# A change to a kernel

A Trainium2 kernel in raw Bass. Each change is traced through the code before it is run; then its result is given, and at the end why.

## The inputs

From the reference program:

~~~python
D_MODEL = 1024
BATCH = 1
SEQ = 128
DEPTH = 1
DEC_BATCH = 1
DEC_SEQ = 2048
PAST_LEN = 128
GRID_W = 64
D_HYENA = 512
D_RET = 512
N_RET_HEADS = 4
RET_HEAD_DIM = D_RET // N_RET_HEADS
RET_CHUNK = 128
SHORT_CONV = 3
FILTER_EMB = 33
FILTER_HIDDEN = 64
N_EXPERTS = 16
EC_CAPACITY_FACTOR = 2
D_EXPERT = 1024
ROPE_BASE = 10000.0
EPS = 1e-6
IN_COLS = 3 * D_HYENA + 4 * D_RET + 2 * D_MODEL
kernel_name = "hybrid_hyena_retention_ec_dit_step"
F32 = jnp.float32
~~~

The reference program's inputs, by name, type and shape:

~~~text
x_prompt: float32 [1, 128, 1024]
x_sample: float32 [1, 2048, 1024]
state_ret_fwd: float32 [1, 1, 4, 128, 128]
state_ret_bwd: float32 [1, 1, 4, 128, 128]
c: float32 [1, 1024]
c_ctx: float32 [1024]
w_mod: float32 [1, 1024, 6144]
b_mod: float32 [1, 6144]
norm1_g: float32 [1, 1024]
w_in: float32 [1, 1024, 5632]
hy_conv_w: float32 [1, 3, 1536]
hy_conv_b: float32 [1, 1536]
hy_f_w1: float32 [1, 33, 64]
hy_f_b1: float32 [1, 64]
hy_f_freq: float32 [1, 64]
hy_f_w2: float32 [1, 64, 64]
hy_f_b2: float32 [1, 64]
hy_f_w3: float32 [1, 64, 1024]
hy_decay: float32 [1, 1024]
hy_bias: float32 [1, 512]
ret_decay_fwd: float32 [1, 4]
ret_decay_bwd: float32 [1, 4]
ret_gn_g: float32 [1, 512]
w_hy_o: float32 [1, 512, 1024]
w_ret_o: float32 [1, 512, 1024]
w_out: float32 [1, 1024, 1024]
norm2_g: float32 [1, 1024]
w_router: float32 [1, 1024, 16]
w_e_gate: float32 [1, 16, 1024, 1024]
w_e_up: float32 [1, 16, 1024, 1024]
w_e_down: float32 [1, 16, 1024, 1024]
norm_f_g: float32 [1024]
~~~

## The kernel

This version passes the check below. Parts that the changes do not touch are left out, as marked.

~~~python
import numpy as np
import concourse.bass as bass
from concourse import mybir
from contextlib import ExitStack
F32 = mybir.dt.float32
I32 = mybir.dt.int32
BF16 = mybir.dt.bfloat16
F32R = mybir.dt.float32r
ALU = mybir.AluOpType
ACT = mybir.ActivationFunctionType
AX = mybir.AxisListType
P = 128
DM = 1024
KT = DM // P
LAT, CTX = 2048, 128
NLAT = LAT // P
NT = NLAT + 1
# ... lines 18 to 21 left out
NE, CAP, CCAP = 16, 2 * LAT // 16, 2 * CTX // 16
# ... lines 23 to 25 left out
EPS = 1e-6
# ... lines 27 to 29 left out
        self.sem = sem
        self.steps, self.k, self.next = list(steps), len(steps), 0
        assert len(set(self.steps)) == self.k
    def give(self, eng):
        eng.sem_inc(self.sem, 2 * self.k)
    def at(self, rnd, step):
        return (rnd + 2) * self.k + self.steps.index(step) + 1
    def inc(self, step):
        assert self.steps[self.next % self.k] == step, (self.steps[self.next % self.k], step)
        self.next += 1
        return self.sem, 1
# ... lines 41 to 55 left out
    sb = lambda n, sh, dt=F32: ctx.enter_context(nc.sbuf_tensor(f"{phase}_{n}", sh, dt))
    pb = lambda n, sh: ctx.enter_context(nc.psum_tensor(f"{phase}_{n}", sh, F32))
    def sem(n):
        s["own"].append(s["stack"].enter_context(nc.semaphore(f"{phase}_{n}")))
        return s["own"][-1]
# ... lines 61 to 64 left out
        for sem in each if isinstance(each, list) else [each]:
            sp.sem_inc(sem, HAD)
def retire(sp, s):
    for sem in s["last"]:
# ... lines 69 to 71 left out
def constants():
# ... lines 73 to 80 left out
    ahead, behind = (32 * j + n2).ravel().astype(f8), (LAT - 32 * j - n2).ravel().astype(f8)
# ... lines 82 to 92 left out
    n1, k1 = np.arange(P)[:, None], np.arange(K1)[None, :]
    ph = -2 * np.pi * n1 * (k1 + 0.5) / P
    f1 = np.stack([np.cos(ph), np.sin(ph)], axis=2).reshape(P, P)
# ... lines 96 to 116 left out
    n1, k1 = np.arange(K1)[None, :], np.arange(K1)[:, None]
# ... lines 118 to 127 left out
    pos = np.arange(LAT)
# ... lines 129 to 150 left out
def phase_filters(nc, d, s):
# ... lines 152 to 157 left out
    with ExitStack() as ctx:
        sb, pb, sem, counted = makers(nc, ctx, s, "filters")
# ... lines 160 to 165 left out
        parts = sb("parts", [P, 2, 512])
# ... lines 167 to 176 left out
        f1 = sb("f1", [P, 2, P])
# ... lines 178 to 205 left out
        with nc.Block() as block:
# ... lines 207 to 219 left out
                        sp.wait_ge(PM.sem, PM.at(t - WB, "parts"))
# ... lines 221 to 244 left out
                        sp.wait_ge(PM.sem, PM.at(9 if p == 7 else 10, "parts"))
# ... lines 246 to 250 left out
                        sp.wait_ge(PM.sem, PM.at(11, "parts"))
# ... lines 252 to 263 left out
            def _(pe):
                for steps in (PL, PM, PR, PT, PS):
                    steps.give(pe)
                def layer(n):
# ... lines 268 to 271 left out
                    w, src = (w1, zt) if n < 5 else (w2, hid1)
# ... lines 273 to 275 left out
                    pe.wait_ge(AM.sem, AM.at(t - 1, "parts"))
# ... lines 277 to 281 left out
                    pe.wait_ge(AM.sem, AM.at(t, "parts"))
                    pe.wait_ge(AR.sem, AR.at(t - 1, "row"))
                    pe.matmul(pmt[0:2, :], sel[:], parts[:, t % 2, :], start=True, stop=True).then_inc(*PR.inc("row"))
                def taps_mm(p):
                    if p >= 2:
                        pe.wait_ge(VT.sem, VT.at(2 * p - 3, "taps"))
                    to = pt[2 * (p % 2):2 * (p % 2) + 2]
# ... lines 289 to 379 left out
                    act.wait_ge(PM.sem, PM.at(t, "parts"))
# ... lines 381 to 424 left out
            def _(v):
# ... lines 426 to 447 left out
                def taps_of(t):
# ... lines 449 to 452 left out
                    src = pt[t % 4]
# ... lines 454 to 526 left out
    sb = lambda n, sh, dt=F32: ctx.enter_context(nc.sbuf_tensor(n, sh, dt))
    sem = lambda n: ctx.enter_context(nc.semaphore(n))
# ... lines 529 to 572 left out
def phase_tokens(nc, d, s):
    with ExitStack() as ctx:
        sb, pb, sem, counted = makers(nc, ctx, s, "tokens")
# ... lines 576 to 590 left out
        eps = sb("eps", [P, 1])
# ... lines 592 to 619 left out
        VF = counted("dve_front", ["rstd"] + [f"h{k}" for k in range(KT // 2, KT)] + ["low"])
# ... lines 621 to 954 left out
def phase_hyena_in(nc, d, s):
    GR = N2 // 4
    NB = len(COLUMNS)
    with ExitStack() as ctx:
        sb, pb, sem, counted = makers(nc, ctx, s, "hyin")
# ... lines 960 to 968 left out
        f1 = sb("f1u", [P, 2 * P])
# ... lines 970 to 986 left out
        AW, VW = (counted(f"{n}_w_hy", [f"w{m}" for m in range(3)]) for n in ("act", "dve"))
# ... lines 988 to 1006 left out
        with nc.Block() as block:
# ... lines 1008 to 1047 left out
            def _(pe):
# ... lines 1049 to 1076 left out
                for i in range(CB):
                    for m in range(3):
                        slot = (3 * i + m) % 2
                        pe.wait_ge(VW.sem, VW.at(i, f"w{m}"))
                        for b, (at, n) in enumerate(COLUMNS):
# ... lines 1082 to 1084 left out
                            to = pz[:, bank(i, m, b), 0:n]
# ... lines 1086 to 1099 left out
            def _(act):
# ... lines 1101 to 1103 left out
                def split(i, m):
                    slot = (3 * i + m) % 2
# ... lines 1106 to 1125 left out
                for m in range(len(PIECES)):
                    act.wait_ge(hld[m % 4], 16 * (m // 4 + 1))
                    src, at = piece(m)
# ... lines 1129 to 1155 left out
            def _(v):
# ... lines 1157 to 1159 left out
                def split(i, m):
                    slot = (3 * i + m) % 2
# ... lines 1162 to 1183 left out
                for m in range(len(PIECES)):
                    v.wait_ge(h_act, m + 1)
                    src, at = piece(m)
# ... lines 1187 to 1216 left out
def phase_middle(nc, d, s):
# ... lines 1218 to 1223 left out
    with ExitStack() as ctx:
        sb, pb, sem, counted = makers(nc, ctx, s, "middle")
# ... lines 1226 to 1255 left out
        eps = sb("eps5", [P, 1])
# ... lines 1257 to 1267 left out
        py, pcr, pcy = bank[:, 0:4, :], bank[:, 0:2, :], bank[:, 4, :]
# ... lines 1269 to 1286 left out
        VF = counted("dve_mask", ["p"])
# ... lines 1288 to 1454 left out
                        pe.wait_ge(AS.sem, AS.at(LASTP, "k1"))
# ... lines 1456 to 1652 left out
        sb, pb, sem, counted = makers(nc, ctx, s, "merge")
# ... lines 1654 to 1669 left out
        py = pb("py6", [P, 2, 2, 512])
# ... lines 1671 to 1920 left out
def phase_out(nc, d, s):
    LOOP = NLAT - 2
    with ExitStack() as ctx:
        sb, pb, sem, counted = makers(nc, ctx, s, "out")
# ... lines 1925 to 1938 left out
        ml = sb("mT_low", [P, 2, KT, P], F32R)
# ... lines 1940 to 1944 left out
        eps = sb("eps6", [P, 1])
# ... lines 1946 to 1962 left out
        AF, VF = counted("act_m", ["high"]), counted("dve_m", ["low"])
# ... lines 1964 to 1966 left out
        def slot(t, h):
            return 2 if isinstance(t, int) and t == NT - 1 else h
        with nc.Block() as block:
            @block.sync
            def _(sp):
# ... lines 1972 to 1979 left out
                def stores(t, h, k, more):
                    at, ahead = (t * P, (t + 2) * P) if isinstance(t, int) else (sp.snap(t * P), sp.snap((t + 2) * P))
# ... lines 1982 to 2021 left out
            def _(pe):
# ... lines 2023 to 2045 left out
                def parts(t, h):
                    pe.wait_ge(VB.sem, VB.at(t, "hT"))
                    pe.wait_ge(AB.sem, AB.at(t, "hT"))
                    pe.wait_ge(AR.sem, AR.at(t - 2, "ex"))
                    for q in range(KT):
                        c = 32 * (q % 4)
                        mm = pe.matmul(pr[c:c + 32, h, P:2 * P], wr[:, q, :], hT[:, h, q, :], start=(q < 4), stop=(q >= 4))
                    mm.then_inc(*PQ.inc("q"))
# ... lines 2054 to 2076 left out
            def _(act):
# ... lines 2078 to 2098 left out
                def parts(t, h):
                    act.wait_ge(PQ.sem, PQ.at(t, "q"))
                    act.activation(part[:, h, :], pr[:, h, P:2 * P], ACT.Copy).then_inc(*AQ.inc("q"))
# ... lines 2102 to 2133 left out
            def _(v):
# ... lines 2135 to 2138 left out
                def front(t, h):
                    v.wait_ge(AF.sem, AF.at(t, "high"))
                    v.tensor_tensor(ml[:, h].rearrange("p a b -> p (a b)"), mT[:, h].rearrange("p a b -> p (a b)"), mh[:, h].rearrange("p a b -> p (a b)").bitcast(F32),
                                    ALU.subtract).then_inc(*VF.inc("low"))
# ... lines 2143 to 2145 left out
                for j, (c, k) in enumerate(PIECES):
                    v.wait_ge(w_act, j + 1)
                    v.tensor_tensor(wl[:, k:k + 2, c:c + 512], w[:, k:k + 2, c:c + 512],
                                    wh[:, k:k + 2, c:c + 512].bitcast(F32), ALU.subtract).then_inc(w_dve, 1)
                front(1, 1)
                v.wait_ge(ldw, 16 * 9)
                v.scalar_tensor_tensor(scale[:], scale[:], 1.0, gn[:].unsqueeze(1).broadcast_to([P, 2, DM]),
                                       ALU.add, ALU.mult).then_inc(cv, 1)
                v.wait_ge(cv, 2)
                def total(t, h, k, n):
# ... lines 2156 to 2159 left out
                    v.tensor_tensor(x[:, h, :], x[:, h, :], t1[:], ALU.add).then_inc(*VA.inc("x"))
                def norm(t, h, k, n):
                    v.wait_ge(AB.sem, AB.at(t, "std"))
                    v.reciprocal(ssq[:, h:h + 1], ssq[:, h:h + 1]).then_inc(*VB.inc("rstd"))
                    if slot(t, h) < 2:
                        v.wait_ge(rst[h], 16 * k + HAD)
                    v.wait_ge(VB.sem, VB.at(t, "rstd"))
                    v.scalar_tensor_tensor(row[:, slot(t, h), 0:DM], x[:, h, :], ssq[:, h:h + 1], scale[:, n, :],
                                           ALU.mult, ALU.mult).then_inc(*VB.inc("h2a"))
                    v.wait_ge(VB.sem, VB.at(t, "h2a"))
                    v.tensor_tensor(row[:, slot(t, h), 0:DM], row[:, slot(t, h), 0:DM], shift[:, n, :], ALU.add).then_inc(*VB.inc("h2"))
# ... lines 2171 to 2177 left out
                def router(t, h):
# ... lines 2179 to 2184 left out
                    v.tensor_scalar(row[:, slot(t, h), DM:ROW], ex[:, h, :], sm[:, h:h + 1], None, ALU.mult)\
# ... lines 2186 to 2211 left out
SLOTS = CAP + CCAP
GROUPS = [(0, P), (P, P), (CAP, CCAP)]
STREAM = ["g0", "u0"] + sum([[f"g{f}", f"u{f}", f"d{f - 1}"] for f in range(1, KT)], []) + [f"d{KT - 1}"]
NS = len(STREAM)
LEAD = 2
RINGS = {"gu": 4, "d": 4}
STAGES = {"gu": 4, "d": KT}
CUT = DM // 4
def place(name):
    return ("d", int(name[1])) if name[0] == "d" else ("gu", 2 * int(name[1]) + (name[0] == "u"))
def named(kind, n):
    return f"d{n}" if kind == "d" else f"{'gu'[n % 2]}{n // 2}"
# ... lines 2224 to 2229 stand in the diff
        wh = {kind: sb(f"w_high_{kind}", [P, RINGS[kind], DM], F32R) for kind in RINGS}
        wl = {kind: sb(f"w_low_{kind}", [P, RINGS[kind], DM], F32R) for kind in RINGS}
        caps = sb("caps", [P, 2])
        lay = sb("pos_slot", [P, 5, P])
# ... lines 2234 to 2240 stand in the diff
        met = sb("met", [P, 2, 3])
        digit = sb("digit", [P, 2])
        step = sb("step", [P, 2], I32)
        band, seg_b = s["band"], s["seg"]
        few = sb("few", [P, CCAP])
        need = sb("need", [P, 2])
        ends = sb("ends", [P, 2], BF16)
        below = sb("below", [P, NLAT, CAP], BF16)
        below_c = sb("below_c", [P, CCAP], BF16)
        ones = sb("ones", [P, 1], BF16)
        ids = sb("ids", [P, 2, 3], I32)
        sids = sb("sids", [P, 2, 3], I32)
# ... lines 2253 to 2258 left out
        full_c = sb("full_context", [P, KT, CCAP])
# ... lines 2260 to 2266 left out
        rms = sb("final_rms", [P, NT + 3])
        eps = sb("final_eps", [P, 1])
        cid = sb("final_cid", [P, 1], I32)
        arr, prob, over, tie, scan = (ye[:].rearrange("p a b -> p (a b)")[:, 3 * P * n:3 * P * n + 3 * P]
# ... lines 2271 to 2276 left out
        pr, pi, pn = bank[:, 2:4, :], bank[:, 7, SLOTS:SLOTS + 8], bank[:, 6, 0:3]
        def first(n):
            at, m = GROUPS[n]
            return bank[:, 2 * n:2 * n + 2, :].rearrange("p a b -> p (a b)")[:, 0:KT * m].rearrange("p (k c) -> p k c", c=m)
        ldc, stored = sem("ld_c9"), sem("stored_by_out")
        ldb = s["ld_band"]
        rld = {kind: [sem(f"ld_raw_{kind}{j}") for j in range(STAGES[kind])] for kind in STAGES}
        ga, g0 = sem("gather"), [sem(f"gather_first{n}") for n in range(len(GROUPS))]
        sc = [sem(f"added{h}") for h in range(2)]
        pc = sem("pool_spare")
# ... lines 2287 to 2298 stand in the diff
        P0, A0, V0 = (counted(f"{n}_xT_first", [f"g{n}" for n in range(len(GROUPS))]) for n in ("pe", "act", "dve"))
        PD = counted("pe_dn", [f"d{n}" for n in range(4)])
        AW, VW = counted("act_high", STREAM), counted("dve_low", STREAM)
        AG = counted("act_g", [f"g{f}" for f in range(KT)])
        AX, VX = (counted(f"{n}_xT", [f"x{k}" for k in range(KT)]) for n in ("act", "dve"))
        VG = counted("dve_hid", [f"{n}{f}" for f in range(KT) for n in "mcl"])
        AH = counted("act_hid", [f"h{f}" for f in range(KT)])
        AC = counted("act_ctx", [f"c{j}" for j in range(4)])
        VM = counted("dve_below", [f"m{n}" for n in range(NLAT)] + ["mc"])
        VI = counted("dve_ids", ["i0", "i2"])
        VK = counted("dve_keep", ["s0", "s2", "v0", "v2"])
        VD = counted("dve_dn", [f"d{n}" for n in range(4)] + ["c"])
        LAST = NE - 1
        BATCHES = [(0, 5), (5, 9), (9, 14), (14, NT)]
# ... lines 2313 to 2318 left out
        AF = counted("act_final", [n for b, (t0, t1) in enumerate(BATCHES) for n in [f"sq{t}" for t in range(t0, t1)] + [f"std{b}"]] +
                     ["r0", "r1", "r2", "rstd"])
        VF = counted("dve_final", ["one", "eps", "cid"] + [n for b, (t0, t1) in enumerate(BATCHES)
                                                          for n in [f"inv{b}"] + [f"y{t}" for t in range(t0, t1)]] +
                     ["s0", "s1", "s2", "inv", "o0", "o1", "o2"])
        two = below[:].rearrange("p n c -> p (n c)").bitcast(F32)
        spots = [spot[:], two[:, 0:DM], two[:, DM:2 * DM]] + [xs[:, n, 0:DM] for n in range(3)] +                 [ye[:, n, :] for n in range(3)] + [raw["gu"][:, n, :] for n in range(3)]
        def turn_of(t):
            return SPOT[:t].count(SPOT[t])
# ... lines 2328 to 2331 left out
        def tile_out(t):
            return d["y_sample"][t * P:t * P + P, :] if t < NLAT else d["y_prompt"]
# ... lines 2334 to 2336 left out
        def ahead(e, at):
# ... lines 2338 to 2340 left out
        with nc.Block() as block:
            @block.sync
            def _(sp):
                for each, value in s["open"]:
                    sp.wait_ge(each, value)
                sp.sem_inc(stored, 1)
                for dst, src in ((caps[:], d["caps"]), (slot[:], d["slot"])):
                    sp.dma_start(dst, src).then_inc(ldc, 16)
# ... lines 2349 to 2351 left out
                def loads(e):
                    for at, name in enumerate(STREAM):
# ... lines 2354 to 2356 left out
                        sp.wait_ge(VW.sem, VW.at(r, freed))
# ... lines 2358 to 2366 left out
            def _(pe):
                for steps in (PW, PI, PX, PD, P0):
                    steps.give(pe)
                pe.sem_inc(PX.sem, KT)
                for steps in (QB, QC, Q1):
                    steps.give(pe)
                pe.wait_ge(R0.sem, R0.at(0, "as"))
                for n in range(3):
                    pe.transpose(pr[:, 0, P * n:P * n + P], arr[:, n, :], s["ident"][:])
                pe.transpose(pr[:, 0, 3 * P:4 * P], spread, s["ident"][:]).then_inc(*Q1.inc("prob"))
                for i in range(DIGITS):
                    pe.wait_ge(PB.sem, PB.at(i, "reach"))
                    for t in range(CCAP):
                        mm = pe.matmul(pn, seg_b[:, 0:P], reach[:, :, t], start=(t == 0), stop=(t == CCAP - 1))
# ... lines 2381 to 2389 stand in the diff
                    mm = pe.transpose(pr[:, 1, P * n:P * n + P], scan[:, n, :], s["ident"][:])
# ... lines 2391 to 2402 stand in the diff
                        mm = pe.transpose(to[:, at:at + m], xs[0:m, n, P * q:P * q + P], s["ident"][0:m, 0:m])
                    mm.then_inc(*PX.inc(f"x{q}"))
                def turn_next(e, q):
                    if q == 0:
                        pe.wait_ge(ga, e * 48)
                    if q or e > 1:
                        pe.wait_ge(VX.sem, VX.at(e, f"x{q - 1}") if q else VX.at(e - 1, f"x{KT - 1}"))
                    else:
                        pe.wait_ge(V0.sem, V0.at(0, "g2"))
                    turn(q, px)
                def column(e, h, f, name, to):
                    w = place(f"{name}{f}")[1] % RINGS["gu"]
                    high, low = wh["gu"], wl["gu"]
                    pe.wait_ge(VW.sem, VW.at(e, f"{name}{f}"))
                    for q in range(KT):
                        cut = slice(P * q, P * q + P)
                        mm = product(pe, to[:, 0:SLOTS], (high[:, w, cut], low[:, w, cut]), (xh[:, h, q, :], xl[:, h, q, :]),
                                     q == 0, q == KT - 1)
                    mm.then_inc(*PW.inc(f"{name}{f}"))
                def down(e, f):
# ... lines 2423 to 2425 left out
                    pe.wait_ge(VW.sem, VW.at(e, f"d{f}"))
                    pe.wait_ge(VG.sem, VG.at(e, f"l{f}"))
                    for n in range(4):
                        if first:
                            pe.wait_ge(VD.sem, VD.at(e - 1, f"d{n}"))
# ... lines 2431 to 2437 left out
                def down_context(e):
                    pe.wait_ge(AC.sem, AC.at(e - 1, "c3"))
                    for f in range(KT):
                        for c in range(4):
                            mm = pe.matmul(pcx[32 * c:32 * c + CCAP, 0:CUT], full_c[:, f, :], raw["d"][:, f, CUT * c:CUT * c + CUT],
# ... lines 2443 to 2447 left out
                for n, (at, m) in enumerate(GROUPS):
# ... lines 2449 to 2453 left out
                def body(e, h, k, one, two):
                    for f in range(KT):
                        if f == 0:
                            if e:
                                pe.wait_ge(VX.sem, VX.at(e, f"x{KT - 1}"))
                            else:
                                pe.wait_ge(V0.sem, V0.at(0, "g2"))
# ... lines 2461 to 2464 left out
                        pe.wait_ge(VG.sem, VG.at(e, f"c{f - 1}") if f else VG.at(e - 1, f"c{KT - 1}"))
# ... lines 2466 to 2470 left out
                    if two:
                        pe.wait_ge(VX.sem, VX.at(e + 1, f"x{KT - 1}"))
# ... lines 2473 to 2477 left out
            def _(act):
# ... lines 2479 to 2481 left out
                act.sem_inc(AX.sem, KT)
# ... lines 2483 to 2491 left out
                def splits(e, f, more):
                    for at in range(3 * f + LEAD, 3 * f + LEAD + 3):
                        if at < NS or more:
                            r, to = ahead(e, at)
                            yield r, to
                def turned(e, h, q, src):
                    act.wait_ge(PX.sem, PX.at(e, f"x{q}"))
                    act.activation(xh[:, h, q, :], src[:, 0:SLOTS], ACT.Copy).then_inc(*AX.inc(f"x{q}"))
                def squares(t0, t1):
                    for t in range(t0, t1):
# ... lines 2502 to 2504 left out
                        act.activation(junk[:], spots[SPOT[t]], ACT.Square, scale=DM ** -0.5, accum_out=rms[:, t:t + 1])\
                           .then_inc(*AF.inc(f"sq{t}"))
                        for b, (t0, t1) in enumerate(BATCHES):
                            if t == t1 - 1:
                                roots(b)
                def roots(b):
                    t0, t1 = BATCHES[b]
                    act.wait_ge(AF.sem, AF.at(0, f"sq{t1 - 1}"))
                    act.wait_ge(VF.sem, VF.at(0, "eps"))
                    act.activation(rms[:, t0:t1], rms[:, t0:t1], ACT.Sqrt, bias=eps[:]).then_inc(*AF.inc(f"std{b}"))
                for at in range(LEAD):
                    split(0, at)
                for n, (at, m) in enumerate(GROUPS):
                    act.wait_ge(P0.sem, P0.at(0, f"g{n}"))
                    act.activation(xh[:, 0, :, at:at + m], first(n), ACT.Copy).then_inc(*A0.inc(f"g{n}"))
                def body(e, h, k, one, two):
                    act.activation(warm[:], s["ident"][:, 0:1], ACT.Silu)
                    for f in range(KT):
                        todo = list(splits(e, f, one))
                        for r, to in todo[0:2]:
                            split(r, to)
                        act.wait_ge(PW.sem, PW.at(e, f"g{f}"))
                        act.wait_ge(VG.sem, VG.at(e, f"c{f - 1}") if f else VG.at(e - 1, f"c{KT - 1}"))
                        act.activation(act_g[:], pg[:, 0:SLOTS], ACT.Silu).then_inc(*AG.inc(f"g{f}"))
                        if one and f >= KT // 2:
# ... lines 2530 to 2532 left out
                        for r, to in todo[2:3]:
                            split(r, to)
                        act.wait_ge(VG.sem, VG.at(e, f"m{f}"))
                        act.wait_ge(PW.sem, PW.at(e, f"d{f - 2}") if f >= 2 else PW.at(e - 1, f"d{f + KT - 2}"))
                        act.activation(hh[:, f % 2, :], full[:, f % 2, :], ACT.Copy).then_inc(*AH.inc(f"h{f}"))
                        if one and f >= KT // 2:
# ... lines 2539 to 2543 left out
                    act.wait_ge(CP.sem, CP.at(e - 1, "added"))
                    if final(e):
                        act.wait_ge(yst[8], 16)
                    for c in range(4):
                        act.activation(ye[0:CCAP, 2, CUT * c:CUT * c + CUT], pcx[32 * c:32 * c + CCAP, 0:CUT], ACT.Copy)\
                           .then_inc(*AC.inc(f"c{c}"))
                    if final(e):
                        for n, (at, m) in enumerate(GROUPS):
                            act.wait_ge(VF.sem, VF.at(0, f"s{n}"))
                            act.wait_ge(AF.sem, AF.at(0, f"r{n - 1}" if n else "std3"))
                            act.activation(junk[0:m, :], ye[0:m, n, :], ACT.Square, scale=DM ** -0.5,
                                           accum_out=rms[0:m, NT + n:NT + n + 1]).then_inc(*AF.inc(f"r{n}"))
                        act.wait_ge(AF.sem, AF.at(0, "r2"))
                        act.activation(rms[:, NT:NT + 3], rms[:, NT:NT + 3], ACT.Sqrt, bias=eps[:]).then_inc(*AF.inc("rstd"))
# ... lines 2558 to 2570 stand in the diff
                for b in range(2):
                    v.tensor_copy(arr[:, b, :].rearrange("p (e g) -> p e g", g=8), lat[:, b]).then_inc(*R0.inc(f"a{b}"))
                v.tensor_copy(arr[:, 2, 0:P:8], s["aff"][:, NLAT, :]).then_inc(*R0.inc("ac"))
# ... lines 2574 to 2588 stand in the diff
                for i in range(DIGITS):
                    v.wait_ge(RB.sem, RB.at(i - 1, "cand"))
                    for j in range(3):
# ... lines 2592 to 2601 stand in the diff
                                    accum_out=digit[:, 1:2]).then_inc(*RB.inc("mc"))
                    v.wait_ge(QB.sem, QB.at(i, "sum"))
                    v.tensor_scalar(met[:, 0, :], pi[:, 0:3], float(CAP), 0.0, ALU.is_ge, ALU.add,
                                    accum_out=digit[:, 0:1]).then_inc(*RB.inc("ml"))
                    v.wait_ge(RB.sem, RB.at(i, "ml"))
                    v.tensor_scalar(step[:], digit[:], float(1 << (2 * (DIGITS - 1 - i))), None, ALU.mult).then_inc(*RB.inc("step"))
                    v.wait_ge(RB.sem, RB.at(i, "step"))
                    v.tensor_tensor(cand[:], step[:].unsqueeze(2).broadcast_to([P, 2, 3]), rest[:], ALU.bitwise_or)\
                     .then_inc(*RB.inc("cand"))
                    v.tensor_tensor(thr[:], thr[:], step[:], ALU.bitwise_or).then_inc(*RB.inc("thr"))
                v.wait_ge(RB.sem, RB.at(DIGITS - 1, "thr"))
# ... lines 2613 to 2623 stand in the diff
                def running(src, a, b):
                    for n in range(2):
                        v.tensor_tensor_scan(flat(scan, n), flat(src, n), flat(src, n), 0.0, ALU.add, ALU.bypass)\
                         .then_inc(*R1.inc(f"{a}{n}"))
                    done(f"{a}1")
                    for n in range(2):
# ... lines 2630 to 2637 stand in the diff
                                           ALU.mult).then_inc(*R1.inc(f"k{n}"))
                done("k1")
                v.tensor_tensor(tie[:], tie[:], over[:], ALU.add).then_inc(*R1.inc("sel"))
                done("sel")
                running(tie, "p", "f")
                v.wait_ge(Q1.sem, Q1.at(0, "slots"))
                v.tensor_copy(need[:], pi[:, 0:2]).then_inc(*R1.inc("off"))
                done("off")
                for n in range(2):
                    v.tensor_scalar(flat(scan, n), flat(scan, n), need[:, n:n + 1], None, ALU.add)\
                     .then_inc(*R1.inc(f"q{n}"))
                v.wait_ge(Q1.sem, Q1.at(0, "pos"))
# ... lines 2650 to 2659 stand in the diff
                def numbers(e, h, k):
                    v.wait_ge(PI.sem, PI.at(e, "ids"))
                    if e == 2:
                        for sem in g0:
                            v.wait_ge(sem, 16)
                    elif e > 2:
                        v.wait_ge(ga, e * 48 - 96)
                    v.tensor_copy(ids[:, h, 0:2], pi[:, 0:2]).then_inc(*VI.inc("i0"))
                    v.tensor_scalar(ids[0:CCAP, h, 2:3], pi[0:CCAP, 2:3], float(LAT), None, ALU.add)\
                     .then_inc(*VI.inc("i2"))
                def split(e, at):
# ... lines 2671 to 2674 left out
                    v.tensor_tensor(wl[kind][:, w, :], raw[kind][:, n % STAGES[kind], :], wh[kind][:, w, :].bitcast(F32),
                                    ALU.subtract).then_inc(*VW.inc(name))
                def turned(e, h, q, src):
                    v.wait_ge(AX.sem, AX.at(e, f"x{q}"))
                    v.tensor_tensor(xl[:, h, q, :], src[:, 0:SLOTS], xh[:, h, q, :].bitcast(F32), ALU.subtract)\
                     .then_inc(*VX.inc(f"x{q}"))
                def keep(e, h):
# ... lines 2682 to 2686 left out
                    v.wait_ge(CP.sem, CP.at(e - 2, "added"))
                    v.wait_ge(VI.sem, VI.at(e, "i2"))
                    v.tensor_copy(sids[:, h, 0:2], ids[:, h, 0:2]).then_inc(*VK.inc("s0"))
                    v.tensor_copy(sids[0:CCAP, h, 2:3], ids[0:CCAP, h, 2:3]).then_inc(*VK.inc("s2"))
                    v.tensor_copy(vals[:, h, 0:2], xs[:, 0:2, take(e + DM, 1)].rearrange("p a b -> p (a b)"))\
                     .then_inc(*VK.inc("v0"))
                    v.tensor_copy(vals[0:CCAP, h, 2:3], xs[0:CCAP, 2, take(e + DM, 1)]).then_inc(*VK.inc("v2"))
                def scaled(b):
                    t0, t1 = BATCHES[b]
                    v.wait_ge(AF.sem, AF.at(0, f"std{b}"))
                    v.reciprocal(rms[:, t0:t1], rms[:, t0:t1]).then_inc(*VF.inc(f"inv{b}"))
                    v.wait_ge(VF.sem, VF.at(0, f"inv{b}"))
# ... lines 2699 to 2708 stand in the diff
                passed_context(1)
                for at in range(LEAD):
                    split(0, at)
                for n, (at, m) in enumerate(GROUPS):
                    v.wait_ge(A0.sem, A0.at(0, f"g{n}"))
                    v.tensor_tensor(xl[:, 0, :, at:at + m], first(n), xh[:, 0, :, at:at + m].bitcast(F32), ALU.subtract)\
                     .then_inc(*V0.inc(f"g{n}"))
                keep(0, 0)
                numbers(1, 1, 0)
                def body(e, h, k, one, two):
                    for f in range(KT):
                        todo = [ahead(e, at) for at in range(3 * f + LEAD, 3 * f + LEAD + 3) if at < NS or one]
                        for r, to in todo[0:2]:
                            split(r, to)
                        if two and f < 6:
                            if f == 0:
                                v.wait_ge(PI.sem, PI.at(e + 1, "ids"))
                            for n in range(3 * f, min(3 * f + 3, NLAT)):
                                passed(e + 2, n)
                            if f == 5:
                                passed_context(e + 2)
                        if one and f == KT // 2:
                            keep(e + 1, 1 - h)
                        if one and f >= KT // 2:
# ... lines 2733 to 2735 left out
                        v.wait_ge(VG.sem, VG.at(e, f"l{f - 2}") if f >= 2 else VG.at(e - 1, f"l{f + KT - 2}"))
                        v.wait_ge(AH.sem, AH.at(e, f"h{f - 2}") if f >= 2 else AH.at(e - 1, f"h{f + KT - 2}"))
                        v.tensor_tensor(full[:, f % 2, :], pu[:, 0:CAP], act_g[:, 0:CAP], ALU.mult).then_inc(*VG.inc(f"m{f}"))
                        v.tensor_tensor(full_c[:, f, :], pu[:, CAP:SLOTS], act_g[:, CAP:SLOTS], ALU.mult).then_inc(*VG.inc(f"c{f}"))
                        for r, to in todo[2:3]:
                            split(r, to)
                        v.wait_ge(VG.sem, VG.at(e, f"m{f}"))
                        v.wait_ge(AH.sem, AH.at(e, f"h{f}"))
                        v.tensor_tensor(hl[:, f % 2, :], full[:, f % 2, :], hh[:, f % 2, :].bitcast(F32), ALU.subtract)\
                         .then_inc(*VG.inc(f"l{f}"))
                        if one and f >= KT // 2:
                            turned(e + 1, 1 - h, 2 * f - KT + 1, px)
                        if final(e) and f == 2:
                            v.wait_ge(VK.sem, VK.at(e, "v2"))
                            v.wait_ge(ldf, 16)
                            v.tensor_single_scalar(cid[0:CCAP, :], sids[0:CCAP, h, 2:3], CTX - 1, ALU.bitwise_and)\
                             .then_inc(*VF.inc("cid"))
# ... lines 2753 to 2756 left out
                    v.wait_ge(CP.sem, CP.at(e - 1, "added"))
# ... lines 2758 to 2760 left out
                    for n in range(4):
                        g, c = n // 2, n % 2
                        v.wait_ge(PD.sem, PD.at(e, f"d{n}"))
                        if n == 0:
                            v.wait_ge(VK.sem, VK.at(e, "v2"))
                        v.scalar_tensor_tensor(ye[:, g, 512 * c:512 * c + 512], pd[:, n, :], vals[:, h, g:g + 1],
                                               gate2[:, 0, 512 * c:512 * c + 512], ALU.mult, ALU.mult)\
                         .then_inc(*VD.inc(f"d{n}"))
                    v.wait_ge(AC.sem, AC.at(e, "c3"))
                    v.scalar_tensor_tensor(ye[0:CCAP, 2, :], ye[0:CCAP, 2, :],
                                           vals[0:CCAP, h, 2:3], gate2[0:CCAP, 1, :], ALU.mult, ALU.mult)\
                     .then_inc(*VD.inc("c"))
                    if final(e):
                        v.wait_ge(mine, 48)
                        for n, (at, m) in enumerate(GROUPS):
                            v.wait_ge(VD.sem, VD.at(e, ("d1", "d3", "c")[n]))
                            v.tensor_tensor(ye[0:m, n, :], ye[0:m, n, :], xs[0:m, n, 0:DM], ALU.add).then_inc(*VF.inc(f"s{n}"))
                        v.wait_ge(AF.sem, AF.at(0, "rstd"))
                        v.reciprocal(rms[:, NT:NT + 3], rms[:, NT:NT + 3]).then_inc(*VF.inc("inv"))
                        v.wait_ge(VF.sem, VF.at(0, "inv"))
                        for n, (at, m) in enumerate(GROUPS):
                            v.scalar_tensor_tensor(ye[0:m, n, :], ye[0:m, n, :], rms[0:m, NT + n:NT + n + 1], gf[0:m, :],
                                                   ALU.mult, ALU.mult).then_inc(*VF.inc(f"o{n}"))
                experts(v, body)
            @block.gpsimd
            def _(g):
# ... lines 2787 to 2792 stand in the diff
                    else:
                        g.wait_ge(R0.sem, R0.at(0, "bit"))
# ... lines 2795 to 2802 stand in the diff
                def gather(e, h):
                    g.wait_ge(VI.sem, VI.at(e, "i2"))
                    if e > 1:
                        g.wait_ge(PX.sem, PX.at(e - 1, f"x{KT - 1}"))
                    elif e:
# ... lines 2808 to 2818 stand in the diff
                    g.dma_start(spots[SPOT[t]], d["xacc"][t * P:t * P + P, :]).then_inc(xld[SPOT[t]], 16)
                def store_final(t):
                    g.wait_ge(VF.sem, VF.at(0, f"y{t}"))
                    g.dma_start(tile_out(t), spots[SPOT[t]]).then_inc(yst[SPOT[t]], 16)
                def finish(h):
                    for t in range(9):
                        load_final(t)
# ... lines 2826 to 2832 left out
                    g.wait_ge(VW.sem, VW.at(LAST, f"g{KT - 1}"))
# ... lines 2834 to 2837 left out
                    for n, (at, m) in enumerate(GROUPS):
# ... lines 2839 to 2843 left out
                    for m in range(SPOTS):
                        g.wait_ge(yst[m], 16 * SPOT.count(m))
                    for n, (at, m) in enumerate(GROUPS):
                        g.wait_ge(VF.sem, VF.at(0, f"o{n}"))
# ... lines 2848 to 2851 left out
                def body(e, h, k, one, two):
# ... lines 2853 to 2855 left out
                    if one:
                        gather(e + 1, 1 - h)
                    g.wait_ge(VD.sem, VD.at(e, "c"))
                    g.wait_ge(CP.sem, CP.at(e - 1, "added"))
                    carry(CP, "before", 2)
                    for n, (at, m) in enumerate(GROUPS):
                        g.indirect_dma_start(d["xacc"], bass.IndirectOffsetOnAxis(ap=sids[0:m, h, n:n + 1], axis=0),
                                             ye[0:m, n, :], None, compute_op=ALU.add).then_inc(sc[h], 16)
                    g.wait_ge(sc[h], 48 * (k + 1))
                    carry(CP, "added", 3)
# ... lines 2866 to 2868 left out
SCRATCH = {
    "mod": (2, 6 * DM), "kspec": (P, N2, DH), "cspec": (2, P, DH),
    "hT": (P, KT, TOK), "state": (NLAT, P, 512), "v": (NT, P, 512), "gs": (NT, P, 512), "qkT": (NT, P, 1024),
    "kvb": (NLAT, P, 512), "x2": (CB, P, TOK + 2), "uspec": (P, N2, DH), "uctx": (P, DH), "qspec": (P, N2, DH),
# ... lines 2873 to 2899 left out
~~~

## The check

Each version is built for the chip and then run in the instruction-level simulator with its race detector on. The run must end, and the outputs must be finite and agree with the reference within bounds. A version can fail by a data race, a semaphore race, a deadlock, NaN or inf, wrong values, a read of memory that it has not written, or a refusal by the build. The simulator fills memory that was never written with NaN and refuses most reads of bytes that still belong to an earlier tile.

## Change 1, to the kernel above

~~~diff
--- before.py
+++ after.py
@@ -2224,6 +2224,7 @@
 COUNT = {"gu": 2 * KT, "d": KT}
 def phase_experts(nc, d, s):
     DIGITS = 15
+    SPLIT = 4
     with ExitStack() as ctx:
         sb, pb, sem, counted = makers(nc, ctx, s, "experts")
         raw = {kind: sb(f"w_raw_{kind}", [P, STAGES[kind], DM]) for kind in STAGES}
@@ -2234,7 +2235,7 @@
         pos, slot = lay[:, 0:3, :], lay[:, 3:5, :].rearrange("p a b -> p (a b)")
         thr = sb("thr", [P, 2], I32)
         cand = sb("cand", [P, 2, 3], I32)
-        bit = sb("bit", [P, 2, 3], I32)
+        unit = sb("unit", [P, DIGITS - 1, 3], I32)
         rest = sb("rest", [P, 2, 3], I32)
         cnt = sb("cnt", [P, 3], BF16)
         reach = sb("reach", [P, 3, CCAP], BF16)
@@ -2287,12 +2288,13 @@
         CG, CP = counted("pool_gather", ["carry"]), counted("pool_add", ["before", "added"])
         spare = sb("spare9", [P, 4])
         R0 = counted("dve_arrange", ["zero", "a0", "a1", "ac", "as", "prob", "few", "thr", "bit"])
-        RB = counted("dve_bits", ["count", "bit", "next", "mc", "ml", "step", "cand", "thr"])
+        RB = counted("dve_bits", ["count", "next", "mc", "ml", "step", "cand", "thr"])
         PB = counted("pool_bits", ["reach"])
-        R1 = counted("dve_slots", ["gl", "gc", "need", "tl", "tc", "s0", "s1", "e0", "e1", "lim", "k0", "k1",
+        units, pool_below = sem("units"), sem("pool_below")
+        R1 = counted("dve_slots", ["tl", "tc", "s0", "s1", "e0", "e1", "gl", "gc", "need", "lim", "k0", "k1",
                                           "sel", "p0", "p1", "f0", "f1", "off", "q0", "q1", "pos", "ones"])
         QB, QC = counted("pe_bits", ["sum"]), counted("pe_bits_context", ["sum"])
-        Q1 = counted("pe_route", ["prob", "above", "ahead", "slots", "pos"])
+        Q1 = counted("pe_route", ["prob", "ahead", "above", "slots", "pos"])
         PW = counted("pe_stream", STREAM + ["context"])
         PI = counted("pe_ids", ["ids"])
         PX = counted("pe_xT", [f"x{k}" for k in range(KT)])
@@ -2381,9 +2383,9 @@
                     mm.then_inc(*QC.inc("sum"))
                     pe.wait_ge(RB.sem, RB.at(i, "count"))
                     pe.matmul(pi[:, 0:3], seg_b[:, 0:P], cnt[:], start=True, stop=True).then_inc(*QB.inc("sum"))
-                for name, ready, half, src in (("above", "gc", 0, cnt[:, 0:2]), ("ahead", "e1", 1, ends[:]), ("slots", "f1", 1, ends[:])):
+                for name, ready, half, src, to in (("ahead", "e1", 1, ends[:], pi), ("above", "gc", 0, cnt[:, 0:2], pn), ("slots", "f1", 1, ends[:], pi)):
                     pe.wait_ge(R1.sem, R1.at(0, ready))
-                    pe.matmul(pi[:, 0:2], seg_b[:, P * half:P * half + P], src, start=True, stop=True)\
+                    pe.matmul(to[:, 0:2], seg_b[:, P * half:P * half + P], src, start=True, stop=True)\
                       .then_inc(*Q1.inc(name))
                 pe.wait_ge(R1.sem, R1.at(0, "q1"))
                 for n in range(3):
@@ -2391,12 +2393,20 @@
                 mm.then_inc(*Q1.inc("pos"))
                 pe.wait_ge(R1.sem, R1.at(0, "ones"))
                 def index(e):
-                    pe.wait_ge(VM.sem, VM.at(e, "mc"))
+                    if e:
+                        pe.wait_ge(VM.sem, VM.at(e, "mc"))
                     pe.wait_ge(VI.sem, VI.at(e - 1, "i2"))
                     for half in range(2):
                         for n in range(NLAT):
+                            if e == 0 and half == 0:
+                                if n < NLAT - SPLIT:
+                                    pe.wait_ge(VM.sem, VM.at(0, f"m{n}"))
+                                else:
+                                    pe.wait_ge(pool_below, n - NLAT + SPLIT + 1)
                             pe.matmul(pi[:, half:half + 1], below[:, n, P * half:P * half + P], ones[:],
                                       start=(n == 0), stop=(n == NLAT - 1))
+                    if e == 0:
+                        pe.wait_ge(VM.sem, VM.at(0, "mc"))
                     pe.matmul(pi[0:CCAP, 2:3], below_c[:], ones[:], start=True, stop=True).then_inc(*PI.inc("ids"))
                 def turn(q, to):
                     for n, (at, m) in enumerate(GROUPS):
@@ -2558,13 +2568,7 @@
                 experts(act, body)
             @block.vector
             def _(v):
-                for steps in (VG, VM, VI, VX, VK, VD, VW, VF, V0):
-                    steps.give(v)
-                v.sem_inc(VX.sem, KT)
-                v.memset(rms[:], 1.0).then_inc(*VF.inc("one"))
-                v.memset(eps[:], EPS).then_inc(*VF.inc("eps"))
-                for steps in (R0, RB, R1):
-                    steps.give(v)
+                R0.give(v)
                 v.memset(arr[:], 0.0).then_inc(*R0.inc("zero"))
                 v.wait_ge(R0.sem, R0.at(0, "zero"))
                 lat = s["aff"][:, 0:NLAT, :].rearrange("p (g b) e -> p b e g", b=2)
@@ -2574,15 +2578,17 @@
                 v.wait_ge(ldb, 16)
                 v.tensor_tensor(spread.rearrange("p (e g) -> p e g", g=8), s["aff"][:, NLAT, :].unsqueeze(2).broadcast_to([P, NE, 8]),
                                 band[:].unsqueeze(1).broadcast_to([P, NE, 8]), ALU.mult).then_inc(*R0.inc("as"))
+                for steps in (RB, R1, VG, VM, VI, VX, VK, VD, VW, VF, V0):
+                    steps.give(v)
                 v.wait_ge(Q1.sem, Q1.at(0, "prob"))
                 v.tensor_copy(prob[:].rearrange("p a b -> p (a b)"), pr[:, 0, 0:3 * P]).then_inc(*R0.inc("prob"))
                 v.tensor_reduce(few[:], pr[:, 0, 3 * P:4 * P].rearrange("p (g t) -> p t g", g=8), mybir.AxisListType.X, ALU.add)\
                  .then_inc(*R0.inc("few"))
                 v.memset(thr[:], 0).then_inc(*R0.inc("thr"))
                 for j in range(3):
-                    v.memset(cand[:, :, j:j + 1], (j + 1) << (2 * DIGITS - 2))
-                    mm = v.memset(bit[:, :, j:j + 1], (j + 1) << (2 * DIGITS - 2))
+                    mm = v.memset(cand[:, :, j:j + 1], (j + 1) << (2 * DIGITS - 2))
                 mm.then_inc(*R0.inc("bit"))
+                v.wait_ge(units, 1)
                 v.wait_ge(R0.sem, R0.at(0, "bit"))
                 parts = lambda a, n: a[:, 0:2, :] if n == 0 else a[:, 2, :]
                 flat_l = prob[:].rearrange("p a b -> p (a b)")[:, 0:2 * P]
@@ -2592,10 +2598,9 @@
                         mm = v.tensor_scalar(passing[j], flat_l, cand[:, 0, j:j + 1].bitcast(F32), 0.0, ALU.is_ge, ALU.add,
                                              accum_out=cnt[:, j:j + 1])
                     mm.then_inc(*RB.inc("count"))
-                    v.tensor_single_scalar(bit[:], bit[:], 2, ALU.logical_shift_right).then_inc(*RB.inc("bit"))
                     v.wait_ge(RB.sem, RB.at(i - 1, "thr"))
-                    v.wait_ge(RB.sem, RB.at(i, "bit"))
-                    v.tensor_tensor(rest[:], thr[:].unsqueeze(2).broadcast_to([P, 2, 3]), bit[:], ALU.bitwise_or)\
+                    v.tensor_tensor(rest[:], thr[:].unsqueeze(2).broadcast_to([P, 2, 3]),
+                                    unit[:, min(i, DIGITS - 2), :].unsqueeze(1).broadcast_to([P, 2, 3]), ALU.bitwise_or)\
                      .then_inc(*RB.inc("next"))
                     v.wait_ge(QC.sem, QC.at(i, "sum"))
                     v.tensor_scalar(met[:, 1, :], pn, float(CCAP), 0.0, ALU.is_ge, ALU.add,
@@ -2613,11 +2618,6 @@
                 v.wait_ge(ldc, 64)
                 t = lambda n: thr[:, n:n + 1].bitcast(F32)
                 done = lambda name: v.wait_ge(R1.sem, R1.at(0, name))
-                for n, name in enumerate(("gl", "gc")):
-                    v.tensor_scalar(parts(over, n), parts(prob, n), t(n), 0.0, ALU.is_gt, ALU.add,
-                                    accum_out=cnt[:, n:n + 1]).then_inc(*R1.inc(name))
-                v.wait_ge(Q1.sem, Q1.at(0, "above"))
-                v.tensor_tensor(need[:], caps[:], pi[:, 0:2], ALU.subtract).then_inc(*R1.inc("need"))
                 for n, name in enumerate(("tl", "tc")):
                     v.tensor_scalar(parts(tie, n), parts(prob, n), t(n), None, ALU.is_equal).then_inc(*R1.inc(name))
                 flat = lambda a, n: a[:].rearrange("p a b -> p (a b)")[:, 0:256] if n == 0 else a[:, 2, :]
@@ -2630,8 +2630,14 @@
                         v.tensor_copy(ends[:, n:n + 1], scan[:, 1 + n, P - 1:P]).then_inc(*R1.inc(f"{b}{n}"))
                 done("tc")
                 running(tie, "s", "e")
+                for n, name in enumerate(("gl", "gc")):
+                    v.tensor_scalar(parts(over, n), parts(prob, n), t(n), 0.0, ALU.is_gt, ALU.add,
+                                    accum_out=cnt[:, n:n + 1]).then_inc(*R1.inc(name))
                 v.wait_ge(Q1.sem, Q1.at(0, "ahead"))
-                v.tensor_tensor(need[:], need[:], pi[:, 0:2], ALU.subtract).then_inc(*R1.inc("lim"))
+                v.tensor_tensor(need[:], caps[:], pi[:, 0:2], ALU.subtract).then_inc(*R1.inc("need"))
+                done("need")
+                v.wait_ge(Q1.sem, Q1.at(0, "above"))
+                v.tensor_tensor(need[:], need[:], pn[:, 0:2], ALU.subtract).then_inc(*R1.inc("lim"))
                 done("lim")
                 for n in range(2):
                     v.scalar_tensor_tensor(flat(tie, n), flat(scan, n), need[:, n:n + 1], flat(tie, n), ALU.is_le,
@@ -2650,10 +2656,16 @@
                 v.tensor_copy(pos[:].rearrange("p a b -> p (a b)"), pr[:, 1, 0:3 * P]).then_inc(*R1.inc("pos"))
                 v.memset(ones[:], 1.0).then_inc(*R1.inc("ones"))
                 done("ones")
+                v.sem_inc(VX.sem, KT)
                 def passed(e, n):
                     g, b = n // 2, n % 2
                     v.tensor_scalar(below[:, n, :], slot[:], pos[:, b, take(e * 8 + g, 1)], None, ALU.is_ge)\
                      .then_inc(*VM.inc(f"m{n}"))
+                def passed_first():
+                    for n in range(NLAT - SPLIT):
+                        passed(0, n)
+                    v.sem_inc(VM.sem, SPLIT)
+                    VM.next += SPLIT
                 def passed_context(e):
                     v.tensor_scalar(below_c[:], slot[:, 0:CCAP], pos[:, 2, take(e * 8, 1)], None, ALU.is_ge)\
                      .then_inc(*VM.inc("mc"))
@@ -2699,10 +2711,11 @@
                     for t in range(t0, t1):
                         x = spots[SPOT[t]]
                         v.scalar_tensor_tensor(x, x, rms[:, t:t + 1], gf[:], ALU.mult, ALU.mult).then_inc(*VF.inc(f"y{t}"))
-                for n in range(NLAT):
-                    passed(0, n)
+                passed_first()
                 passed_context(0)
                 numbers(0, 0, 0)
+                v.memset(rms[:], 1.0).then_inc(*VF.inc("one"))
+                v.memset(eps[:], EPS).then_inc(*VF.inc("eps"))
                 v.wait_ge(PI.sem, PI.at(0, "ids"))
                 for n in range(NLAT):
                     passed(1, n)
@@ -2787,6 +2800,13 @@
                 g.memset(spare[:], 0.0).then_inc(pc, 1)
                 g.wait_ge(pc, 1)
                 PB.give(g)
+                for i in range(DIGITS - 1):
+                    for j in range(3):
+                        mm = g.memset(unit[:, i, j:j + 1], (j + 1) << (2 * (DIGITS - 2 - i)))
+                mm.then_inc(units, 1)
+                CG.give(g)
+                CP.give(g)
+                g.sem_inc(*CG.inc("carry"))
                 for i in range(DIGITS):
                     if i:
                         g.wait_ge(RB.sem, RB.at(i - 1, "cand"))
@@ -2795,8 +2815,6 @@
                     for j in range(3):
                         mm = g.tensor_scalar(reach[:, j, :], few[:], cand[:, 1, j:j + 1].bitcast(F32), None, ALU.is_ge)
                     mm.then_inc(*PB.inc("reach"))
-                CG.give(g)
-                CP.give(g)
                 def carry(steps, name, column):
                     g.tensor_tensor(spare[:, column:column + 1], spare[:, 0:1], spare[:, 0:1], ALU.add)\
                      .then_inc(*steps.inc(name))
@@ -2808,11 +2826,16 @@
                         g.wait_ge(P0.sem, P0.at(0, "g2"))
                     g.wait_ge(VK.sem, VK.at(e - 1, "v2"))
                     g.wait_ge(CG.sem, CG.at(e - 1, "carry"))
-                    carry(CG, "carry", 1)
+                    if e:
+                        carry(CG, "carry", 1)
                     for n, (at, m) in enumerate(GROUPS):
                         g.indirect_dma_start(xs[0:m, n, :], None, d["h2"],
                                              bass.IndirectOffsetOnAxis(ap=ids[0:m, h, n:n + 1], axis=0))\
                          .then_inc(ga if e else g0[n], 16)
+                g.wait_ge(R1.sem, R1.at(0, "pos"))
+                for n in range(NLAT - SPLIT, NLAT):
+                    g.tensor_scalar(below[:, n, :], slot[:], pos[:, n % 2, n // 2:n // 2 + 1], None, ALU.is_ge)\
+                     .then_inc(pool_below, 1)
                 g.wait_ge(stored, 1)
                 gather(0, 0)
                 def load_final(t):
~~~

### Trace

**Step 1. The hunks in order.**
- H1: adds `SPLIT = 4`.
- H2: `bit` [P,2,3] becomes `unit` [P,14,3] I32.
- H3: RB drops "bit"; new semaphores `units`, `pool_below`; R1 and Q1 reordered.
- H4: route matmuls run ahead, above, slots; "above" writes `pn` (bank 6, columns 0:3), the others `pi` (bank 7).
- H5: `index(0)` waits per tile on VM `m{n}` or `pool_below`; the `mc` wait moves down.
- H6, H7: vector gives only R0 first, the other counters after "as"; `bit` memsets go; waits `units`.
- H8: the shift goes; `rest` ORs with `unit[:, min(i, 13), :]`.
- H9, H10: gl, gc, need move behind `running(tie, "s", "e")`.
- H11, H12: `sem_inc(VX.sem, KT)` moves; `passed_first`; `rms`, `eps` memsets move behind `numbers(0, 0, 0)`.
- H13, H14: GpSimd fills `unit`, gives CG and CP early, adds `g.sem_inc(*CG.inc("carry"))`.
- H15: `gather(0)` skips `carry`; GpSimd writes `below[:, 12:16, :]`.

**Step 2. Values of `unit`.** The old `bit` began at (j+1)<<28 and was shifted before use, giving (j+1)<<(26−2i) in trip i. The new value is (j+1)<<(2·(13−i)), the same: <<26 at i=0, <<12 at i=7, <<0 at i=13. At i=14 the old value was 0 and the new index repeats row 13. That `rest` feeds only the last `cand`; `thr` comes from `step` alone, and no printed line reads `cand` after the loop. The largest constant, 3<<26, has two significant bits. The last memset increments `units` and `v.wait_ge(units, 1)` precedes the first read. All 42 memsets cover the same partitions, and the Trainium skill, "TensorE: Matmul & The Clock Gate", gives GpSimd's queue as strict FIFO per Q7 core, so the last one completing covers the rest.

**Step 3. The removed wait on RB "bit".** Did it protect `rest`? The write of `rest` in trip i follows `v.wait_ge(RB.sem, RB.at(i - 1, "cand"))` at the loop head and the kept wait on "thr". The read of `rest` by `cand` follows the wait on "step", which is later in RB than "next". Both directions stay ordered. RB has k=7 and seven increments in list order.

**Step 4. Later gives.** RB, R1, VM and the rest are given before any increment on them. PE's first RB wait is `at(0, "count")` = 14+1 = 15, above the give of 14. R1 has k=21, give 42, smallest wait 43. `VI.at(-1, "i2")` = 4 is met by the give, long before `index(0)`. VX reaches 16+8 = 24 before the first `turned`; `VX.at(1, "x0")` = 25 agrees. VF keeps the order one, eps, cid, and the reader in `roots` waits on "eps".

**Step 5. Route order and banks.** R1 increments run tl, tc, s0, s1, e0, e1, gl, gc, need, lim, matching the list; Q1 runs prob, ahead, above, slots, pos.
- "ahead" writes bank 7 after e1; the last earlier read of `pi` ("ml", trip 14) precedes the wait on RB "thr".
- "above" writes bank 6 after gc; the last read of `pn` ("mc", trip 14) precedes the same wait. Vector reading `pi` meanwhile touches bank 7 only.
- "need" waits Q1 "ahead"; "lim" waits `done("need")` and Q1 "above".
- `cnt` is rewritten by gl and gc after the trip-14 matmul, which "ml" waited for through QB.
- `ends` is rewritten by f0, f1 after "ahead" completed; "slots" writes `pi` after f1, behind `done("need")`.
- `over` is read by "sel" after `done("k1")`.

The value is caps − ahead − above as before. No edge is missing here.

**Step 6. GpSimd writes `below`.** All operands are in SBUF, and the form (fp32 input, pointer scalar, `is_ge`, bf16 output) is the one `reach` uses. The index `pos[:, n % 2, n // 2]` equals `passed(0, n)` with b = n%2 and column 0·8+g: n=12 gives [0, 6], n=15 gives [1, 7]. `g.wait_ge(R1.sem, R1.at(0, "pos"))` covers `pos`; `slot` is covered through vector's earlier `ldc` wait. PE waits `pool_below` ≥ 1, 2, 3, 4 for n = 12..15, all single steps from engine instructions. `passed(1, n)` overwrites these tiles after `PI.at(0, "ids")`, which follows PE's reads and so GpSimd's writes.

**Step 7. CG.** k=1: give 2, then the new `sem_inc` makes 3 = `CG.at(0, "carry")`. `gather(0)` waits for 2, `gather(1)` for 3, `gather(2)` for 4 from the first `carry`. The plain increment is issued before the digit loop and ahead of every CG wait on the same queue, with no CG increment in flight. The count holds.

**Step 8. VM in `passed_first`.** VM has k = 17 and give 34; `at(0, m_n)` = 35+n, `at(0, "mc")` = 51. Vector issues twelve `tensor_scalar` instructions (n = 0..11), each adding 1 on completion, then at once `v.sem_inc(VM.sem, SPLIT)`. The total is 34+12+4 = 50, and "mc" makes 51, so the end count is right and later rounds agree.

Is the +4 ordered behind the twelve completions? No wait stands between `passed(0, 11)` and the `sem_inc`. The Trainium skill, "PSUM — Partial Sum Buffer", states that semaphore operations run on the sequencer, which waits only for earlier instructions to be dispatched, not completed, so such an increment is no completion signal. With a vector queue eight deep, several of the 256-column compares can be in flight when the +4 lands.

In the old code PE waited only for 51. Now it waits for 35..46 in `pe.wait_ge(VM.sem, VM.at(0, f"m{n}"))`. By hand: with m0..m6 complete the value is 41; the +4 makes 45. The waits for m7 (42), m8 (43), m9 (44) and m10 (45) pass while those tiles are unwritten. The wait for m11 (46) passes once m7 completes. These waits can be met by either the completions or the unordered +4. The jump also steps over values PE waits on: from 41 the count never rests at 42, 43 or 44.

The matmul on `below[:, n, 0:128]` can then overlap vector's write of that tile. The `mc` wait at 51 needs all thirteen completions plus 4 and remains sound.

**Step 9. Other plain increments.** `v.sem_inc(VX.sem, KT)` follows `done("ones")` with no VX increment in flight, and every VX wait lies at 32 or above or is vector's own later one. The gives of step 4 likewise precede all completions on their semaphores. Only the VM increment sits behind unfinished increments of its own semaphore.

**Step 10. Weighing.** Steps 2 to 7 and 9 close; space grows by 144 bytes per partition. The fault is in step 8: an increment not ordered with PE's new waits on VM 35..46. The ambiguity of those waits exists on every schedule and arises at the wait, before the matmul; the data race on `below` is its consequence. The forecast is a semaphore race on `dve_below`, with a data race on `below` as the second possibility.

Verdict before the run: it fails with a semaphore race (chance of passing: 27 in 100).

### Result

The version read memory that it had not written, or went out of bounds.

~~~text
RuntimeError: Attempt to read data for sbuf tensor experts_below (id: 176) accessed memory that's potentially conflicting with
  - out_w_router (line 56, 
~~~

## Trying a fix

Step 8 found this fault. `experts_below` (id 176) is the tensor read; line 56 goes with `out_w_router`, and the message is cut after it. `v.sem_inc(VM.sem, SPLIT)` must be issued only after "m11" completes, at count 46, so a wait there supplies the order.

~~~diff
--- before.py
+++ after.py
@@ -2665,4 +2665,5 @@
                     for n in range(NLAT - SPLIT):
                         passed(0, n)
+                    v.wait_ge(VM.sem, VM.at(0, f"m{NLAT - SPLIT - 1}"))
                     v.sem_inc(VM.sem, SPLIT)
                     VM.next += SPLIT
~~~

Vector now waits for 46, which needs all twelve completions, before it adds 4. PE's waits for 35 to 46 can then be met only by the tiles they name, and the +4 is ordered after every increment they count. "mc" still brings 51. The wait needs nothing from another engine, so it adds no cycle, and no space changes. The remaining risk is a second fault hidden behind the early read, such as one in the GpSimd writes or the moved gives. Chance of passing: 88 in 100.

The patched version passed the check.

The run confirms that the early read of `below` is gone and that the added wait brings no deadlock; the patched version was not run on a chip. The patch cures the fault and keeps the whole change. It gives up an overlap: vector waits for "m11" before it issues `passed_context(0)`. The "must" of the try is too strict, since another place would be the +4 ahead of the first compare, with PE's waits on `m{n}` raised by `SPLIT`.

## Why change 1 failed

The rule of the Trainium skill, "PSUM — Partial Sum Buffer", decides the case: a sequencer instruction waits for dispatch, not completion, of what precedes it. Before the change `index(0)` waited on VM only for "mc" at 51, which completions alone could reach, so no tile was read early. By that page a chip is exposed too: stale bytes could be summed into `ids` (not run).

The trace in hindsight. Step 8 found the cause and its VM counts hold; step 10 chose the wrong symptom: "The forecast is a semaphore race on `dve_below`". It assumed that an ambiguous wait is reported before the matmul it releases. No step asked what `below` holds before `passed(0, n)`. The printed code shows no earlier write under that name; `two` is only a view for the final tiles. The check states that most reads of bytes that still belong to an earlier tile are refused, and the early matmul is stopped as such a read. The call of `index(0)` is not printed; if it follows the wait on "ones" directly, PE can already be waiting when the +4 lands.

Two slips, both harmless. Step 4: "R1 has k=21, give 42, smallest wait 43"; the list has 22 names, so the give is 44, and the smallest printed wait, `done("tc")`, is 46. Step 9: "every VX wait lies at 32 or above"; `turn_next` waits for `VX.at(1, "x0")` = 25, still above 24.

To carry over. Where a change adds waits on intermediate values of a counted semaphore, check each plain `sem_inc` on it that such a wait does not count: it must be ordered after the wait, or after the increments that the wait counts. Then check whether the buffer read too early has been written yet under its own name: if not, expect a refused read where the bytes still belong to an earlier tile.
